# A change to a kernel

A Trainium2 kernel in Tile. Each change is traced through the code before it is run; then its result is given, and at the end why.

## The inputs

From the reference program:

~~~python
D_MODEL = 1024
BATCH = 1
SEQ = 256
DEPTH = 1
N_HEADS = 8
HEAD_DIM = 64
ATTN_WIDTH = N_HEADS * HEAD_DIM
KV_RANK = 128
IDX_HEADS = 8
IDX_DIM = 64
TOPK_MAX = 256
Q_BLOCK = 128
CHUNK = 128
GMLP_GROUPS = 4
GMLP_GROUP_DIM = 128
GMLP_WIDTH = GMLP_GROUPS * GMLP_GROUP_DIM
NUM_BUCKETS = 32
MAX_DISTANCE = 128
N_GROUPS = 4
EXPERTS_PER_GROUP = 8
N_EXPERTS = N_GROUPS * EXPERTS_PER_GROUP
TOP_K_INNER = 2
D_FF_EXPERT = 256
EPS = 1e-6
IN_SIZES = (ATTN_WIDTH, KV_RANK, IDX_HEADS * IDX_DIM, IDX_DIM, IDX_HEADS, GMLP_WIDTH, GMLP_WIDTH, D_MODEL, D_MODEL)
IN_COLS = ATTN_WIDTH + KV_RANK + IDX_HEADS * IDX_DIM + IDX_DIM + IDX_HEADS + 2 * GMLP_WIDTH + 2 * D_MODEL
DEPTH_2 = 2
D_RG = D_MODEL
RG_HEADS = 8
RG_HEAD_DIM = D_RG // RG_HEADS
D_ML = D_MODEL
ML_HEADS = 4
ML_HEAD_DIM = D_ML // ML_HEADS
D_MIX = D_RG + D_ML
D_IN = 2 * D_RG + 3 * D_ML
CONV_WIDTH = 4
RG_C = 8.0
ML_CHUNK = 128
_drawn_inputs = setup_inputs
def setup_inputs(seed=0):
    out = dict(first_inputs(seed))
    for name, value in second_inputs(seed + 1).items():
        if name != "x":
            out[name + "_2"] = value
    return out
def setup_inputs(seed=0):
    import zlib
    import numpy as np
    out = dict(_drawn_inputs(seed))
    spreads = {}
    factors = {'kv_norm_g': 4.859,
     'ln_v_g': 8.0,
     'ln_v_b': 8.0,
     'b_spatial': 8.0,
     'norm2_g': 3.461,
     'router_group_b': 3.947,
     'router_expert_b': 3.647,
     'final_norm_g': 5.505,
     'norm_g_2': 8.0,
     'rg_conv_b_2': 6.334,
     'rg_w_a_2': 3.06,
     'rg_b_a_2': 8.0,
     'rg_b_x_2': 8.0,
     'ml_conv_b_2': 8.0,
     'ml_w_if_2': 8.0,
     'ml_norm_g_2': 8.0,
     'final_g_2': 2.854}
    for name, (base, spread) in spreads.items():
        noise = np.random.default_rng([zlib.crc32(name.encode()), seed]).standard_normal(out[name].shape)
        drawn = base * np.exp(spread * noise) if base else spread * noise
        out[name] = __import__('jax').numpy.asarray(drawn.astype(out[name].dtype))
    for name, factor in factors.items():
        out[name] = (out[name] * factor).astype(out[name].dtype)
    return out
~~~

## The kernel

This version passes the check below. Parts that the changes do not touch are left out, as marked.

~~~python
from contextlib import ExitStack
import numpy as np
import concourse.bass as bass
import concourse.tile as tile
from concourse import mybir
from concourse._compat import with_exitstack
F32 = mybir.dt.float32
F32R = mybir.dt.float32r
I32 = mybir.dt.int32
AF = mybir.ActivationFunctionType
OP = mybir.AluOpType
AX = mybir.AxisListType
P = 128
T = 256
D = 1024
KT = 8
NEXP = 32
CAP = 64
# ... lines 19 to 141 left out
def model(ctx, tc, A, out, dbg=None):
    nc = tc.nc
    V, S, G, TE, SY = nc.vector, nc.scalar, nc.gpsimd, nc.tensor, nc.sync
    cp = ctx.enter_context(tc.tile_pool(name="cp", bufs=1))
    wp = ctx.enter_context(tc.tile_pool(name="wp", bufs=8))
    pp = ctx.enter_context(tc.tile_pool(name="pp", bufs=1, space=bass.MemoryType.PSUM))
    dr = ctx.enter_context(tc.tile_pool(name="dr", bufs=1, space=bass.MemoryType.DRAM))
    uid = [0]
    def nm(s):
        uid[0] += 1
        return f"{s}_{uid[0]}"
    def psum(tag="mm", bufs=4):
        return pp.tile([P, 512], F32, tag=tag, name=nm(tag), bufs=bufs)
    def psum_a():
        return psum("at", 2)
    def psum_t():
        return psum("tp", 2)
    def f32(ap):
        return ap.bitcast(F32)
    def dump(name, ap):
        if dbg is not None and name in dbg:
# ... lines 163 to 167 left out
    SY.dma_start(out=x1[:, 0, :], in_=xr[:, 0, :])
    S.dma_start(out=cst[:, 0:NCFIRST], in_=A["cst"][:, 0:NCFIRST])
    SY.dma_start(out=x1[:, 1, :], in_=xr[:, 1, :])
    S.dma_start(out=vec[:, 0:NFIRST], in_=A["vecs"][:, 0:NFIRST])
# ... lines 172 to 174 left out
    def cc(name):
        o, n = _CST[name]
        return cst[:, o:o + n]
    ident, eps, one, mhalf = cc("ident"), cc("eps"), cc("one"), cc("mhalf")
# ... lines 179 to 181 left out
        SY.dma_start(out=t, in_=A["rows"][0:1, o:o + n].to_broadcast([P, n]))
# ... lines 183 to 185 left out
    V.tensor_scalar(out=onesr, in0=ident, scalar1=0.0, scalar2=1.0, op0=OP.mult, op1=OP.add)
    ones = f32(onesr[:])
    V.tensor_copy(idr, ident[0:4, 0:4])
    def spread(pool, tag, cols, o):
        n = cols.shape[1]
        parts = [pool.tile([P, 4], F32R, tag=f"sp{j}", name=nm("sp"), bufs=2) for j in range(2)]
        V.tensor_copy(parts[0][:, 0:n], cols)
        V.tensor_tensor(out=parts[1][:, 0:n], in0=cols, in1=f32(parts[0][:, 0:n]), op=OP.subtract)
        for j, x in enumerate(parts):
            dg = pool.tile([P, 4, P], F32R, tag=tag, name=nm("dg"), bufs=2)
            G.tensor_tensor(out=dg[:, 0:n], in0=ident.rearrange("p (o t) -> p o t", o=1).to_broadcast([P, n, P]),
                            in1=f32(x[:, 0:n]).rearrange("p (v o) -> p v o", o=1).to_broadcast([P, n, P]), op=OP.mult)
            TE.matmul(o, lhsT=onesr, rhs=dg[:, 0:n].rearrange("p v t -> p (v t)"), start=j == 0, stop=j == 1)
    def wload(src, n, rows=P):
# ... lines 200 to 204 left out
        SY.dma_start(out=v, in_=src)
        return t
    def mm3(o, nk, term, start=True, stop=True, keep=False):
        for k in range(nk):
            lh, ll, rh, rl = term(k)
            pin = tc.keep_in_program_order if keep else lambda r: None
            pin(TE.matmul(o, lhsT=lh, rhs=rh, start=start and k == 0, stop=False))
            pin(TE.matmul(o, lhsT=lh, rhs=rl, start=False, stop=False))
            pin(TE.matmul(o, lhsT=ll, rhs=rh, start=False, stop=stop and k == nk - 1))
    def col_chunk(w, c0, n, kt=KT):
        return wload(w[:, c0:c0 + n].rearrange("(k p) c -> p k c", p=P), kt * n)
    splits = {}
    def split(h, l, src):
        splits[S] = S.activation(out=h, in_=src, func=AF.Copy)
        splits[V] = V.tensor_tensor(out=l, in0=src, in1=f32(h), op=OP.subtract)
    UNIT = 1024
    sp = None
    def split_cols(t, n, w, kt=KT, into=None):
# ... lines 223 to 228 left out
        for k0, c0 in order:
            m = min(w, n - c0)
            h, l = into.pop(0) if into else (sp.tile([P, UNIT], F32R, tag=tag, name=nm(tag)) for tag in ("wh", "wl"))
            hv, lv = (x[:, 0:per * m].rearrange("p (k c) -> p k c", k=per) for x in (h, l))
            src = tv[:, k0:k0 + per, c0:c0 + m]
            split(hv, lv, src)
# ... lines 235 to 246 left out
    def head_scale(i, junk, g2):
        ss, u = sums[:, i], scales[0][:, i, :]
        for n in range(2):
            j = junk[:, 512 * n:512 * n + 512]
            meansq(half(x1, i, n), ss[:, 0, n:n + 1], j, S)
            V.scalar_tensor_tensor(out=j, in0=j, scalar=1.0, in1=g2[n], op0=OP.mult, op1=OP.mult, accum_out=ss[:, 1, n:n + 1])
        V.scalar_tensor_tensor(out=u[:, 0:1], in0=ss[:, 0, 0:1], scalar=EPS, in1=ss[:, 0, 1:2], op0=OP.add, op1=OP.add)
        V.scalar_tensor_tensor(out=u[:, 1:2], in0=u[:, 0:1], scalar=EPS, in1=ss[:, 1, 0:1], op0=OP.mult, op1=OP.add)
        V.tensor_tensor(out=u[:, 1:2], in0=u[:, 1:2], in1=ss[:, 1, 1:2], op=OP.add)
        return rsqrt(u, 0)
    def token_scale(o, acc, j, src, junk, last):
        meansq(src, acc[:, j:j + 1], junk[:, 0:src.shape[1]], S)
        if j == 1:
            r = V.scalar_tensor_tensor(out=o, in0=acc[:, 0:1], scalar=EPS, in1=acc[:, 1:2], op0=OP.add, op1=OP.add)
        elif j:
            r = V.tensor_tensor(out=o, in0=o, in1=acc[:, j:j + 1], op=OP.add)
        if last:
# ... lines 264 to 274 stand in the diff
    def meansq(src, o, junk, eng):
        if eng is S:
            return S.activation(out=junk, in_=src, func=AF.Square, scale=D ** -0.5, accum_out=o)
        else:
            return V.scalar_tensor_tensor(out=junk, in0=src, scalar=1.0 / D, in1=src, op0=OP.mult, op1=OP.mult, accum_out=o)
    def rsqrt(o, e=EPS):
        if e:
            G.tensor_scalar(out=o, in0=o, scalar1=e, scalar2=None, op0=OP.add)
        return G.tensor_tensor(out=o, in0=o, in1=mhalf.to_broadcast(list(o.shape)), op=OP.pow)
    def transpose_to(xn, emit):
        for k2 in range(4):
            pt = psum_a() if k2 % 2 else psum_t()
            for a in range(2):
                k = 2 * k2 + a
                for i in range(2):
                    TE.transpose(pt[:, a * T + i * P:a * T + (i + 1) * P], xn[:, i, k * P:(k + 1) * P], ident)
            for a in range(2):
                emit(2 * k2 + a, pt[:, a * T:(a + 1) * T])
    cact = cp.tile([P, KT], F32, name="cact")
    mods = [cp.tile([P, 16], F32, name=f"mods{l}") for l in range(2)]
# ... lines 295 to 316 stand in the diff
        l, c, a = folds.pop()
        pt = psum_t()
        for j in range(4):
            TE.matmul(pt[:, j:j + 1], lhsT=a[:, j * P:(j + 1) * P], rhs=cc("r32"), start=True, stop=True)
        m = mods[l][:, 4 * c:4 * c + 4]
        V.tensor_tensor(out=m, in0=pt[:, 0:4], in1=vc(f"bad{l}", 4 * c, 4), op=OP.add)
        if c in (2, 3):
            V.scalar_tensor_tensor(out=m, in0=m, scalar=1.0, in1=vc(f"ng{l}", 4 * (c - 2), 4), op0=OP.add, op1=OP.mult)
    lams = [cp.tile([P, 2, 8], F32, name=f"lams{l}") for l in range(2)]
    def lam_consts():
        V.tensor_tensor(out=vc("ng0", 0, 8), in0=vc("ng0", 0, 8), in1=vc("fng", 0, 8), op=OP.mult)
        for l in range(2):
            c8, c9 = lams[l][:, 0], lams[l][:, 1]
            lam = vc(f"lam{l}", 0, 8)
            G.tensor_scalar(out=c8, in0=lam, scalar1=-1.0, scalar2=None, op0=OP.mult)
# ... lines 332 to 344 left out
    for p in range(NP + 1):
        if p < NP:
            gu = [[w[0, 2 * p + q].rearrange("(p k) c -> p k c", k=KT) for w in (A["w_gate"], A["w_up"])] for q in range(2)]
            if p:
                chunks += [(("g", p), [w[:, 4 * hf:4 * hf + 4, :] for w in gu[q]]) for hf in range(2) for q in range(2)]
            else:
                chunks += [(("g", p), [w[:, 2 * j:2 * j + 2, :] for q in range(2) for w in gu[q]]) for j in range(4)]
        if p:
            chunks += [(("d", p - 1), [A["w_down"][0, 2 * (p - 1) + q].rearrange("(f p) c -> p f c", p=P)[:, :, 512 * n:512 * n + 512] for q in range(2)])
# ... lines 354 to 356 left out
    def eload():
# ... lines 358 to 360 left out
        at = nslot[0] % 17
# ... lines 362 to 368 left out
        loaded.setdefault(key, []).append(t)
        o = 0
        for src in parts:
            n = src.shape[1] * src.shape[2]
            tc.keep_in_program_order(SY.dma_start(out=t[:, o:o + n].rearrange("p (a b) -> p a b", a=src.shape[1]), in_=src))
# ... lines 374 to 378 left out
    be = side.enter_context(tc.tile_pool(name="b1e", bufs=1, side="right"))
    with tc.tile_pool(name="b1", bufs=1) as bp, tc.tile_pool(name="sp1", bufs=3) as sp:
# ... lines 381 to 403 left out
        SY.dma_start(out=rb, in_=A["rel_bias"])
        SY.dma_start(out=cs2, in_=A["cst2"])
        SY.dma_start(out=wuk, in_=A["w_uk"][0].rearrange("r h d -> r (h d)"))
        SY.dma_start(out=wuv, in_=A["w_uv"][0].rearrange("r h d -> r (h d)"))
        SY.dma_start(out=cst[:, NCFIRST:], in_=A["cst"][:, NCFIRST:])
        SY.dma_start(out=vec[:, NFIRST:], in_=A["vecs"][:, NFIRST:])
# ... lines 410 to 412 left out
        pt = psum()
# ... lines 414 to 416 left out
        jk = bp.tile([P, 2, D], F32, tag="hl", name="jk")
# ... lines 418 to 429 left out
        hl = bp.tile([P, KT, T], F32R, tag="hl", name="hl")
# ... lines 431 to 437 left out
        pb = psum_t()
        TE.matmul(pb[0:8, 0:256], lhsT=rb, rhs=cs2[:32, 384:640], start=True, stop=True)
        S.activation(out=brow[:, 0:256], in_=pb[0:8, 0:256], func=AF.Copy)
        bd = dr.tile([P, 8, 384], F32, name="bd")
        SY.dma_start(out=bd.rearrange("p h j -> h p j"), in_=brow.rearrange("h (o j) -> h o j", o=1).to_broadcast([8, P, 384]))
# ... lines 443 to 449 left out
        S.activation(out=qiT[:, 0:256], in_=pck[:, 256:512], func=AF.Copy)
        csq = be.tile([P, T], F32, tag="rel", name="csq", bufs=3)
        S.activation(out=csq, in_=pck[:, 0:256], func=AF.Square)
# ... lines 453 to 455 left out
        last = S.activation(out=csd, in_=pms[:, 0:256], func=AF.Sqrt, scale=1.0 / 128, bias=eps)
        with tc.issue_after(last.ins):
            S.activation(out=cact, in_=vc("c", 0, 8), func=AF.Silu)
        V.reciprocal(out=csd, in_=csd)
        ckT = be.tile([P, T], F32, name="ckT")
        V.scalar_tensor_tensor(out=ckT, in0=pck[:, 0:256], scalar=vc("kvg"), in1=csd, op0=OP.mult, op1=OP.mult)
        ps = psum()
        proj(first[1], two(ps))
        S.activation(out=qiT[:, 256:768], in_=ps, func=AF.Copy)
        ps = psum()
        proj(first[2], [(0, 128, ps[:, 0:256]), (128, 72, ps[:72, 256:512])])
        S.activation(out=qiT[:, 768:1024], in_=ps[:, 0:256], func=AF.Copy)
# ... lines 468 to 471 left out
        V.tensor_scalar(out=wiT[64:72, :], in0=ps[64:72, 256:512], scalar1=float(np.float32((8 ** -0.5) * (64 ** -0.5))), scalar2=None, op0=OP.mult)
        wi = be.tile([P, 2, 8], F32, name="wi")
        pt = psum_t()
# ... lines 475 to 478 left out
        for i in range(2):
            n = 128 * (i + 1)
            acc = be.tile([P, n], F32, name=f"acc{i}")
            for j2 in range(2):
                pr = [psum_a(), psum_a()]
# ... lines 484 to 507 left out
        SY.dma_start(out=wsp, in_=A["w_spatial"][0].rearrange("g i j -> i g j"))
# ... lines 509 to 520 left out
        for i in range(2):
            n = 128 * (i + 1)
            s = sc[i]
            for j2 in range(2):
                pr = [psum_a(), psum_a()]
# ... lines 526 to 538 left out
            for h in range(8):
                last = S.activation(out=s[:, h, :], in_=s[:, h, :], func=AF.Exp, bias=mx[:, h:h + 1], accum_out=sm[:, h:h + 1])
# ... lines 541 to 562 left out
        with tc.issue_after(last.ins):
            last = lam_consts()
        side.close()
        we = moe.enter_context(tc.tile_pool(name="we", bufs=5, side="right", reuse_waits="tile"))
        units = [(0, c) for c in range(4)]
# ... lines 568 to 574 left out
        for c in range(2):
            t = col_chunk(w_in, 1736 + 256 * c, 256)
            f = split_cols(t, 256, 256)
            pb = [psum(), psum()]
# ... lines 579 to 602 left out
        G.affine_select(out=wsp, in_=wsp, pattern=[[0, 4], [-1, P]], compare_op=OP.is_ge, fill=0.0, base=0, channel_multiplier=1)
        wsT = ba.tile([P, 512], F32, name="wsT")
        pt = psum_t()
        for g in range(4):
            TE.transpose(pt[:, g * P:(g + 1) * P], wsp[:, g, :], ident)
        S.activation(out=wsT, in_=pt, func=AF.Copy)
# ... lines 609 to 626 left out
        G.tensor_tensor(out=rwv, in0=rwv, in1=vc("n2g", 0, 8).rearrange("p (k o) -> p k o", o=1).to_broadcast([P, KT, 36]), op=OP.mult)
# ... lines 628 to 644 left out
        for q, (w, xh, xl) in enumerate(((A["w_proj_b"][0], gmh, gml), (A["w_proj_a"][0], oh_, ol_))):
            for c in range(2):
                t = wload(w[:, 512 * c:512 * c + 512].rearrange("(k p) c -> p k c", p=P), 2048)
                f = split_cols(t, 512, 256, 4)
                for a2 in range(2):
                    ps = psum()
# ... lines 651 to 657 left out
        mh = bp.tile([P, KT, T], F32R, tag="hh", name="mh")
        ml = bp.tile([P, KT, T], F32R, tag="hl", name="ml")
        for a in range(4):
            s_ = slice(2 * a, 2 * a + 2)
            V.tensor_tensor(out=sg[0][:, s_, :], in0=sg[0][:, s_, :], in1=sg[1][:, s_, :], op=OP.add)
            S.activation(out=mh[:, s_, :], in_=sg[0][:, s_, :], func=AF.Copy)
            V.tensor_tensor(out=ml[:, s_, :], in0=sg[0][:, s_, :], in1=f32(mh[:, s_, :]), op=OP.subtract)
        dump("mergedT", sg[0])
        def out_proj(w, nk, xh, xl, finish, into, between=None, ahead=None, late={}, pieces=1):
            acc = {}
            for i in range(2):
                for n in range(2):
                    m = 512 // (pieces if i and n else 1)
                    for c in range(0, 512, m):
                        acc[i, n, c] = (psum_a() if c else psum())[:, 0:m]
            fs = []
            for k2 in range(nk // 2):
                t = wload(w[k2 * 256:(k2 + 1) * 256, :].rearrange("(k p) c -> p k c", p=P), 2048)
                fs.append(split_cols(t, 1024, 512, 2, into=into() if k2 == nk // 2 - 1 else None))
                if between:
                    between()
                if k2 < nk // 2 - 2:
                    steps = [(2 * k2 + kk, *x) for kk in range(2) for x in acc]
                elif k2 == nk // 2 - 2:
                    before = list(splits.values())
                    continue
                else:
                    steps = [(k, *x) for x in acc for k in range(nk - 4, nk)]
                for k, i, n, c in steps:
                    if ahead and (k, i, n) == (nk - 4, 0, 1):
                        with ExitStack() as st:
                            for x in before:
                                st.enter_context(tc.issue_after(x.ins))
                            ahead()
                    if (k, n, i) in late and not c:
                        late[k, n, i]()
                    ps = acc[i, n, c]
                    mm3(ps, 1, lambda _: (xh(k, i), xl(k, i)) + fs[k // 2](k % 2, 512 * n + c, 512 * n + c + ps.shape[1]),
                        start=k == 0, stop=k == nk - 1, keep=k2 == nk // 2 - 1)
                    if k == nk - 1:
                        finish(i, n, c, ps)
        top.close()
        ro = moe.enter_context(tc.tile_pool(name="ro", bufs=1, side="right", reuse_waits="tile"))
        rbr = row(ro, "rb")
        iota = ro.tile([P, 256], F32, name="iota")
        SY.dma_start(out=iota, in_=A["cst3"])
        r2 = ro.tile([P, 2, 4], F32, name="r2")
        lg = ro.tile([P, 2, 36], F32, name="lg")
        def small(n, name):
            return ro.tile([P, 2, n], F32, name=nm(name))
        prio = cc("prio")
        gmx, gat, gq, pen = small(1, "gmx"), small(4, "gat"), small(1, "gq"), small(4, "pen")
        m8, k8 = small(8, "m8"), small(8, "k8")
        le, tk, key, M, oh1, oh2, ovm = (small(32, x) for x in ("le", "tk", "key", "M", "oh1", "oh2", "ovm"))
        pm, tmp = le, tk
# ... lines 713 to 728 stand in the diff
                r = TE.transpose(pt[:, k * P:(k + 1) * P], x1[:, i, (4 * n + k) * P:(4 * n + k + 1) * P], ident)
                if keep:
                    tc.keep_in_program_order(r)
            V.tensor_copy(h2T[:, i, 4 * n:4 * n + 4, :].rearrange("p k t -> p (k t)"), pt)
        def r_logits(i, n, keep=False):
            if n == 0:
                rlg[i] = psum_a()
            for k in range(4 * n, 4 * n + 4):
                r = TE.matmul(rlg[i][:, 0:36], lhsT=h2T[:, i, k, :], rhs=rwv[:, k, :], start=k == 0, stop=k == KT - 1)
                if keep:
                    tc.keep_in_program_order(r)
            return r
        def r_choice(i):
            V.scalar_tensor_tensor(out=lg[:, i, :], in0=rlg[i][:, 0:36], scalar=r2[:, i, 3:4], in1=rbr, op0=OP.mult, op1=OP.add)
            V.tensor_reduce(out=gmx[:, i, :], in_=lg[:, i, 0:4], axis=AX.X, op=OP.max)
            V.scalar_tensor_tensor(out=gat[:, i, :], in0=lg[:, i, 0:4], scalar=gmx[:, i, :], in1=prio[:, 0:4], op0=OP.is_equal, op1=OP.mult)
            V.tensor_reduce(out=gq[:, i, :], in_=gat[:, i, :], axis=AX.X, op=OP.max)
            V.tensor_scalar(out=pen[:, i, :], in0=gat[:, i, :], scalar1=gq[:, i, :], scalar2=NEG, op0=OP.not_equal, op1=OP.mult)
            V.tensor_tensor(out=le[:, i, :].rearrange("p (g e) -> p g e", g=4), in0=lg[:, i, 4:36].rearrange("p (g e) -> p g e", g=4),
                            in1=pen[:, i, :].rearrange("p (g o) -> p g o", o=1).to_broadcast([P, 4, 8]), op=OP.add)
            V.max(out=m8[:, i, :], in_=le[:, i, :])
            V.scalar_tensor_tensor(out=tk[:, i, :], in0=le[:, i, :], scalar=m8[:, i, 1:2], in1=prio, op0=OP.is_ge, op1=OP.mult)
            V.scalar_tensor_tensor(out=key[:, i, :], in0=le[:, i, :], scalar=m8[:, i, 0:1], in1=tk[:, i, :], op0=OP.is_equal, op1=OP.add)
            V.max(out=k8[:, i, :], in_=key[:, i, :])
# ... lines 753 to 765 stand in the diff
        def fin1(i, n, c, ps):
            nonlocal rlast
            w = ps.shape[1]
            xs = half(x1, i, n)[:, c:c + w]
            V.tensor_tensor(out=xs, in0=xs, in1=ps, op=OP.add)
            jk = bp.tile([P, KT, T], F32, tag="sg0", name=nm("jk")).rearrange("p k t -> p (k t)")
# ... lines 772 to 793 stand in the diff
                self.pg = s4
                if g:
                    self.pg = bp.tile([P, 2, 2], F32, tag="pg", name=nm("pg"), bufs=2)
                    with tc.issue_after(last.ins):
                        V.tensor_scalar(out=self.pg, in0=s4[:, :, 0:2], scalar1=-float(256 * g), scalar2=None, op0=OP.add)
                self.oht = bp.tile([P, 2, 256], F32R, tag="sOH", name=nm("oht"), bufs=2)
# ... lines 800 to 803 left out
        def onehot(g):
            s = Slots(g)
            for i in range(2):
                s.half(i)
# ... lines 808 to 816 stand in the diff
        V.tensor_scalar(out=ngm, in0=gmx, scalar1=-1.0, scalar2=None, op0=OP.mult)
        gex, gsum = small(4, "gex"), small(1, "gsum")
# ... lines 819 to 826 stand in the diff
            V.tensor_tensor(out=ee, in0=m8[:, :, 1:2], in1=m8[:, :, 0:1], op=OP.subtract)
            S.activation(out=ee, in_=ee, func=AF.Exp)
# ... lines 829 to 834 stand in the diff
            xg = [bp.tile([P, KT, P], F32, tag="xg", name=nm("xg"), bufs=3) for _ in range(2)]
            for k2 in range(KT // 2):
                ps = psum()
                for a in range(2):
                    k = 2 * k2 + a
                    n = 0
                    for i in range(2):
                        for part in (h2h, h2l):
                            TE.matmul(ps[:, 256 * a:256 * a + 256], lhsT=part[i][:, k, :], rhs=oht[:, i, :], start=n == 0, stop=n == 3)
                            n += 1
                for q in range(2):
                    for a in range(2):
# ... lines 847 to 850 left out
                        else:
                            S.activation(out=xg[q][:, k, :], in_=o, func=AF.Copy, scale=vc("n2gp", k))
            return xg
        with tc.issue_after(placed.ins):
            xgs = dict(enumerate(gather(oht0)))
        pr = psum_t()
        for i in range(2):
            TE.matmul(pr[:, 0:32], lhsT=ones, rhs=M[:, i, :], start=i == 0, stop=i == 1)
        ovi = bp.tile([1, 1], I32, name="ovi")
        with tc.issue_after(last.ins):
            V.tensor_reduce(out=ovi, in_=pr[0:1, 0:32], axis=AX.X, op=OP.max)
        while folds:
            ada_fold()
        over = nc.values_load(ovi[0:1, 0:1], min_val=0, max_val=2 * T)
        with tc.If(over > CAP):
# ... lines 866 to 868 left out
                V.scalar_tensor_tensor(out=cw[:, i, :], in0=oh2[:, i, :], scalar=s4[:, i, 3:4], in1=tmp[:, i, :], op0=OP.mult, op1=OP.add)
            V.tensor_tensor(out=cw, in0=cw, in1=ovm, op=OP.mult)
            hfT = [bp.tile([P, KT, P], F32, name=nm("hfT"), **at) for at in (dict(tag="xg", bufs=3), dict(tag="bc"))]
            for i in range(2):
# ... lines 873 to 879 stand in the diff
                gus = [psum(), psum()]
# ... lines 881 to 894 stand in the diff
                        TE.transpose(pt[:, f * P:(f + 1) * P], sil[:, f * P:(f + 1) * P], ident)
                    heT = bp.tile([P, T], F32, tag="heT", name=nm("heT"), bufs=2)
                    V.tensor_copy(heT, pt[:, 0:256])
# ... lines 898 to 915 stand in the diff
            wd = loaded["d", pair]
            sil, ohs = hidden.pop(pair)
            pt = psum_t()
            for f in range(2):
                TE.transpose(pt[:, f * P:(f + 1) * P], sil[:, f * P:(f + 1) * P], ident)
            heT = bp.tile([P, T], F32, tag="heT", name=nm("heT"), bufs=2)
            S.activation(out=heT, in_=pt[:, 0:256], func=AF.Copy)
            ys = [(bp if n else ro).tile([P, 2, 512], F32R, tag=f"y{n}", name=nm("ys")) for n in range(2)]
            for n, y in enumerate(ys):
                po = psum()
# ... lines 926 to 929 left out
                S.activation(out=y[:, 0, :], in_=po, func=AF.Copy)
                V.tensor_tensor(out=y[:, 1, :], in0=po, in1=f32(y[:, 0, :]), op=OP.subtract)
            ready.append((ys, ohs))
        def back(then=None):
            ys, ohs = ready.pop()
            for i in range(2):
                for n, y in enumerate(ys):
                    ps = psum()
                    for part in range(2):
                        r = TE.matmul(ps, lhsT=ohs[:, i * P:(i + 1) * P], rhs=y[:, part, :], start=part == 0, stop=part == 1)
# ... lines 940 to 944 left out
        for pair in range(NP):
            eloads(6 * pair + 23)
            ws = loaded["g", pair]
            xg = xgs[pair]
# ... lines 949 to 960 stand in the diff
                    o = q * CAP
                    if pair:
                        w = ws[2 * (k // 4) + q][:].rearrange("p (g k c) -> p g k c", g=2, k=4)[:, :, k % 4, :]
                    else:
                        w = ws[k // 2][:].rearrange("p (q g k c) -> p q g k c", q=2, g=2, k=2)[:, q, :, k % 2, :]
                    r = TE.matmul(gu[64 * q:64 * q + 64, :], lhsT=xg[:, k, o:o + CAP], rhs=w, start=k == 0, stop=k == KT - 1)
# ... lines 967 to 973 stand in the diff
                with tc.issue_after(r.ins) if pair + 1 < NP else ExitStack():
                    back()
            if pair % 2 and pair + 1 < NP:
                xgs[pair + 1], xgs[pair + 2] = gather(onehot((pair + 1) // 2))
# ... lines 978 to 980 left out
        G.tensor_tensor(out=g, in0=g, in1=g, op=OP.mult)
        g2 = [psum_a(), psum_a()]
        for k in range(8):
            TE.matmul(g2[k // 4][:, (k % 4) * P:(k % 4 + 1) * P], lhsT=ident[0:8, k:k + 1].to_broadcast([8, P]), rhs=g, start=True, stop=True)
# ... lines 985 to 988 left out
        last = back(lambda i: i or head_scale(0, jk, g2))
        last = warm(16, last, h2h[0][:, 0:4, :])
        dump("x1m", x1)
    with tc.tile_pool(name="b2", bufs=1, reuse_waits="tile") as bp, tc.tile_pool(name="sp2", bufs=3, reuse_waits="tile") as sp:
# ... lines 993 to 997 left out
        SY.dma_start(out=wif, in_=A["gates"])
        units = []
        def unit():
            if units:
                ada_unit(bp, *units.pop(0))
            else:
                ada_fold()
        class Head:
            def __init__(self, l):
                self.l = l
                self.xn = a8("xn")[:, 0:2 * D].rearrange("p (i d) -> p i d", i=2)
                self.hh, self.hl = fmv(a8("hh", F32R)), fmv(a8("hl", F32R))
                self.pins = [None] * 4
                self.junk = a8("junk")
            def norm(self, *parts):
                r = {}
                for i, n, on in parts or [(i, n, V if n else S) for i in range(2) for n in range(2)]:
                    o, x, u = half(self.xn, i, n), half(x1, i, n), scales[self.l][:, i, 1:2]
                    if on is S:
                        r[0] = S.activation(out=o, in_=x, func=AF.Copy, scale=u)
# ... lines 1018 to 1020 left out
            def transpose(self, i, keep=False):
                self.pt = [psum_t(), psum_a()]
                for k in range(8):
                    r = TE.transpose(self.pt[k // 4][:, k % 4 * P:(k % 4 + 1) * P], self.xn[:, i, k * P:(k + 1) * P], ident)
                    if keep:
                        tc.keep_in_program_order(r)
                self.turned = r
            def evac(self, i):
                m = mods[self.l]
                for k4, pt in enumerate(self.pt):
                    t = self.junk[:, 1024 * i + 512 * k4:1024 * i + 512 * k4 + 512]
                    for k in range(4):
                        kk = 4 * k4 + k
                        o, x = (y[:, k * P:(k + 1) * P] for y in (t, pt))
                        sc, b = m[:, 8 + kk:9 + kk], m[:, kk:kk + 1]
                        if k4:
                            self.pins[0] = S.activation(out=o, in_=x, func=AF.Identity, scale=sc, bias=b)
# ... lines 1038 to 1040 left out
                    h, lo = (x[:, 4 * k4:4 * k4 + 4, i * P:(i + 1) * P] for x in (self.hh, self.hl))
                    if k4:
                        self.pins[0] = S.activation(out=h, in_=t, func=AF.Copy)
                    else:
                        self.pins[1] = V.tensor_copy(h, t)
                    if k4 and self.l and not i:
                        return lambda: V.tensor_tensor(out=lo, in0=t, in1=f32(h), op=OP.subtract)
                    self.pins[2 + k4] = V.tensor_tensor(out=lo, in0=t, in1=f32(h), op=OP.subtract)
# ... lines 1049 to 1052 left out
        head.transpose(0)
        head_scale(1, jk[:, 1024:2048], g2)
        head.evac(0)
        head.norm((1, 0, V), (1, 1, S))
# ... lines 1057 to 1063 stand in the diff
            w_in2 = A["w_in_2"][l]
            dump(f"hT{l}", f32(hhv))
            def tm_product(i, f, after=None):
                o = psum()[:, 0:256]
                for k in range(KT):
                    with tc.issue_after(after.ins) if after and k > 3 else ExitStack():
                        mm3(o, 1, lambda _: (hhv[:, k, i * P:(i + 1) * P], hlv[:, k, i * P:(i + 1) * P]) + f(k, 0, 256),
                            start=k == 0, stop=k == KT - 1)
                return o
            gz0 = bp.tile([P, 2, 256], F32, tag="gz0", name=nm("gz0"))
            for i in range(2):
                S.activation(out=gz0[:, i, :], in_=tm_product(i, heads[l], None if i else head.turned), func=AF.Silu)
            def fm_chunk(c0, evac):
                f = split_cols(col_chunk(w_in2, c0, 256), 256, P)
                ps = psum()
                for a in range(2):
                    mm3(ps[:, 256 * a:256 * a + 256], KT, lambda k: f(k, 128 * a, 128 * a + 128) + (hhv[:, k, :], hlv[:, k, :]))
# ... lines 1081 to 1083 left out
            def padded_chunks(c0, name, wname, bname, out, after=None):
                xv = fmv(a8(name), 259)
                G.memset(xv[:, :, 0:3], 0.0)
                for c in range(4):
                    def ev(ps, c=c):
                        S.activation(out=xv[:, 2 * c:2 * c + 2, 3:259], in_=ps[:].rearrange("p (a t) -> p a t", a=2), func=AF.Copy)
                    if after is None or c > 1:
                        fm_chunk(c0 + 256 * c, ev)
                    else:
                        with ExitStack() as st:
                            for x in after:
# ... lines 1095 to 1097 left out
                    for a in range(2):
                        k = 2 * c + a
                        S.activation(out=o[:, a, :], in_=xv[:, k, 3:259], func=AF.Identity, scale=vc(wname, 24 + k), bias=vc(bname, k))
# ... lines 1101 to 1106 left out
            def xg_out(c):
                ks = slice(2 * c, 2 * c + 2)
                return xg_[:, ks], lambda: split(xgh[:, ks], xgl[:, ks], xg_[:, ks])
            padded_chunks(0, "xr", f"rcw{l}", f"rcb{l}", xg_out, head.pins)
            xch, xcl = fmv(a8("xch", F32R)), fmv(a8("xcl", F32R))
            def xc_out(c):
                t = bp.tile([P, 2, T], F32, tag="wt", name=nm("xc"), bufs=2)
                ks = slice(2 * c, 2 * c + 2)
                def then():
                    og_last[0] = S.activation(out=t, in_=t, func=AF.Silu)
                    split(xch[:, ks], xcl[:, ks], t)
                return t, then
            xm = padded_chunks(2048, "xm", f"mcw{l}", f"mcb{l}", xc_out)
            if l == 0:
                g = wload(A["rows"][0:1, _ROW["fng"][0]:_ROW["fng"][0] + D].to_broadcast([P, D]), D)
                for i in range(2):
                    V.tensor_tensor(out=x1[:, i, :], in0=x1[:, i, :], in1=g[:, 0:D], op=OP.mult)
            c8, c9 = lams[l][:, 0], lams[l][:, 1]
            vv = a8("v")[:, 0:2056].rearrange("p (i h e) -> p i h e", i=2, h=4)
            G.memset(vv[:, :, :, 256:257], 1.0)
            rt, it = fmv(a8("rt")), fmv(a8("it"))
            wr = wp.tile([P, 2048], F32, tag="w", name=nm("w"))
            for q, nmw in enumerate(("rg_w_a_2", "rg_w_x_2")):
# ... lines 1130 to 1239 left out
            def weights():
# ... lines 1241 to 1244 left out
                for h in range(4):
                    pm = psum_t()
                    for j in range(2):
                        TE.matmul(pm[:, 0:256], lhsT=idr[:, h:h + 1].to_broadcast([4, P]), rhs=nMs[j], start=j == 0, stop=j == 1)
                    wt = bp.tile([P, 512], F32, tag="wt", name=nm("wt"), bufs=2)
                    md = bp.tile([P, T], F32, tag="ht", name=nm("md"), bufs=2)
                    V.tensor_tensor(out=md.rearrange("p (i t) -> p i t", i=2), in0=pm[:, 0:256].rearrange("p (i t) -> p i t", i=2),
                                    in1=cc("mdiag").rearrange("p (o t) -> p o t", o=1).to_broadcast([P, 2, P]), op=OP.add)
# ... lines 1253 to 1256 left out
            def outputs():
                for h in range(4):
                    ps = [psum_a(), psum_t()]
# ... lines 1260 to 1268 left out
                    for i in range(2):
# ... lines 1270 to 1272 left out
                        S.activation(out=jt, in_=hv, func=AF.Square, scale=1.0 / 16, accum_out=sq8[:, 2 * h + i:2 * h + i + 1])
# ... lines 1274 to 1278 left out
            mh_, ml_ = a8("mh", F32R), a8("ml", F32R)
            mhv, mlv = fmv(mh_), fmv(ml_)
            def emit_m(k, pt):
                S.activation(out=mhv[:, k, :], in_=pt, func=AF.Copy, scale=vc(f"mlg{l}", k))
                V.scalar_tensor_tensor(out=mlv[:, k, :], in0=pt, scalar=vc(f"mlg{l}", k), in1=f32(mhv[:, k, :]), op0=OP.mult, op1=OP.subtract)
# ... lines 1284 to 1286 left out
            for c, then in enumerate((weights, outputs, lambda: transpose_to(hs, emit_m), lambda: None)):
                def ev(ps, c=c):
                    hs_ = slice(2 * c, 2 * c + 2)
                    t = bp.tile([P, 2, T], F32, tag="wt", name=nm("rz"), bufs=2)
                    S.activation(out=t, in_=ps[:].rearrange("p (a t) -> p a t", a=2), func=AF.Silu)
                    V.tensor_tensor(out=t, in0=t, in1=th[:, hs_], op=OP.mult)
                    S.activation(out=rhv[:, hs_], in_=t, func=AF.Copy)
                    V.tensor_tensor(out=rlv[:, hs_], in0=t, in1=f32(rhv[:, hs_]), op=OP.subtract)
# ... lines 1295 to 1300 left out
                else:
                    first = []
                    fm_chunk(1024, first.append)
# ... lines 1304 to 1307 left out
            o = _ROW[f"bga{l}"][0]
            SY.dma_start(out=gb[:, 0:D], in_=A["rows"][0:1, o:o + D].to_broadcast([P, D]))
            for n in range(2):
                pb = psum_t()
# ... lines 1312 to 1318 stand in the diff
                SY.dma_start(out=gr[:, 0:D], in_=A["rows"][0:1, _ROW["fg"][0]:_ROW["fg"][0] + D].to_broadcast([P, D]))
                fss = bp.tile([P, 2, 4], F32, tag="fss", name=nm("fss"))
            def final(i):
                u = fss[:, i, 3:4]
                for n in range(2):
# ... lines 1324 to 1326 left out
                    else:
                        S.activation(out=xs, in_=xs, func=AF.Copy, scale=u)
                    (S, SY)[n].dma_start(out=orr[:, i, 512 * n:512 * n + 512], in_=xs)
            def fin2(i, n, c, ps):
                w = ps.shape[1]
                cs = slice(512 * n + c, 512 * n + c + w)
                last = n and c + w == 512
# ... lines 1334 to 1340 left out
                if l:
                    token_scale(fss[:, i, 3:4], fss[:, i], n + c // 256, xs, fj, last)
                    V.tensor_tensor(out=xf[:, i, cs], in0=xs, in1=gr[:, cs], op=OP.mult)
                    if last:
                        final(i)
                else:
                    if i and n and not c:
                        head.rest = head.evac(0)
                    r = token_scale(scales[1][:, i, 1:2], sums[:, i].rearrange("p a n -> p (a n)"), n + c // 256, xs, head.junk[:, 1024 * i:], last)
                    if i and last:
                        with tc.issue_after(r.ins):
                            head.rest()
                    if last:
                        head.norm((i, 0, V), (i, 1, S))
            out_proj(A["w_out_2"][l], 16,
# ... lines 1356 to 1362 left out
_RAW = ["x", "w_in", "w_uk", "w_uv", "rel_bias", "w_spatial", "w_proj_a", "w_proj_b", "w_out", "w_gate", "w_up", "w_down",
# ... lines 1364 to 1368 left out
    a["rows"] = pack_rows(i)
    a["gates"] = pack_gates(i)
    a["cst"], a["cst2"], a["cst3"] = constants()
    return a
# ... lines 1373 to 1379 stand in the diff
    with tile.TileContext(nc, schedule_with_timeline_sim=True) as tc:
        model(tc, aps, out)
    r = run_bass_kernel_spmd(nc, [{f"in_{k}": v for k, v in arrays.items()}], core_ids=[0])
    return r.results[0]["out_0"]
~~~

## The check

Each version is built for the chip and then run in the instruction-level simulator with its race detector on. The run must end, and the outputs must be finite and agree with the reference within bounds. A version can fail by a data race, a semaphore race, a deadlock, NaN or inf, wrong values, a read of memory that it has not written, or a refusal by the build. The simulator fills memory that was never written with NaN and refuses most reads of bytes that still belong to an earlier tile. Tile gives a tile its slot at its first write; tiles of one tag take their slots in the order in which the code first writes them, while other ready work may be reordered; a deadlock over slots is found when the kernel is built.

## Change 1, to the kernel above

~~~diff
--- before.py
+++ after.py
@@ -264,11 +264,13 @@
             rsqrt(o, 0)
             return r
     heads = {}
-    def warm(n, after, x):
+    def warm(n, after, x, keep=False):
         pt = psum_t()
         with tc.issue_after(after.ins):
             for _ in range(n):
                 r = TE.matmul(pt, lhsT=onesr, rhs=x, start=True, stop=True)
+                if keep:
+                    tc.keep_in_program_order(r)
         return r
     def head_load(l):
         heads[l] = split_cols(col_chunk(A["w_in_2"][l], 4096, 256), 256, 256, into=wtiles())
@@ -295,22 +297,28 @@
     def ada_load(l, c):
         return [wload(A["w_ada_2"][l][hf * 512:(hf + 1) * 512, c * 512:(c + 1) * 512].rearrange("(k p) c -> p k c", p=P), 2048) for hf in range(2)]
     def ada_unit(pool, l, c, ws=None, a=None):
+        acc = psum()
+        for hf, w in enumerate(ws or ada_load(l, c)):
+            r = ada_mm(acc, w, hf)
+        if ws is None:
+            ada_fold()
+        ada_end(pool, l, c, acc, a)
+        return r
+    def ada_mm(acc, w, hf, pin=lambda r: r):
+        for k in range(4):
+            r = pin(TE.matmul(acc[32 * k:32 * k + 32, :], lhsT=cact[:, hf * 4 + k:hf * 4 + k + 1].to_broadcast([P, 32]), rhs=w[:, k * 512:(k + 1) * 512],
+                              start=hf == 0, stop=hf == 1))
+        return r
+    def ada_end(pool, l, c, acc, a=None):
         if a is None:
             a = pool.tile([P, 512], F32, tag="ada", name=nm("ada"), bufs=2)
-        acc = psum()
-        for hf, w in enumerate(ws or ada_load(l, c)):
-            for k in range(4):
-                r = TE.matmul(acc[32 * k:32 * k + 32, :], lhsT=cact[:, hf * 4 + k:hf * 4 + k + 1].to_broadcast([P, 32]), rhs=w[:, k * 512:(k + 1) * 512],
-                              start=hf == 0, stop=hf == 1)
         S.activation(out=a, in_=acc, func=AF.Copy)
-        if ws is None:
-            ada_fold()
         if c < 4:
             folds.append((l, c, a))
         else:
             gates.append(a)
-        return r
     folds, gates = [], []
+    nexts = [(1, c) for c in range(4)]
     def ada_fold():
         if not folds:
             return
@@ -713,16 +721,12 @@
         s4 = ro.tile([P, 2, 4], F32, name="s4")
         h2T = bp.tile([P, 2, KT, P], F32, tag="sg1", name="h2T")
         rlg, rank, rlast = {}, {}, None
-        h2h, h2l, h2 = {}, {}, {}
+        h2h, h2l = ([ro.tile([P, KT, P], F32R, name=f"h2{x}{i}") for i in range(2)] for x in "hl")
         def x1k(i):
             return x1[:, i, :].rearrange("t (p k) -> t k p", k=KT)
-        def r_tokens(i, pool):
-            h2[i] = pool.tile([P, D], F32, tag=f"y{i}", name=nm("h2"))
-            h2h[i], h2l[i] = (pool.tile([P, KT, P], F32R, name=f"h2{x}{i}") for x in "hl")
-            h2k = h2[i].rearrange("t (k p) -> t k p", k=KT)
-            S.activation(out=h2h[i], in_=x1k(i), func=AF.Copy, scale=r2[:, i, 3:4])
-            S.activation(out=h2k, in_=x1k(i), func=AF.Copy, scale=r2[:, i, 3:4])
-            V.tensor_tensor(out=h2l[i], in0=h2k, in1=f32(h2h[i][:]), op=OP.subtract)
+        def r_tokens(i, n):
+            c = slice(64 * n, 64 * n + 64)
+            split(h2h[i][:, :, c], h2l[i][:, :, c], x1k(i)[:, :, c])
         def r_transpose(i, n, keep=False):
             pt = psum_t()
             for k in range(4):
@@ -753,13 +757,18 @@
             V.tensor_scalar(out=M[:, i, :], in0=key[:, i, :], scalar1=k8[:, i, 1:2], scalar2=None, op0=OP.is_ge)
             for j, oh in enumerate((oh1, oh2)):
                 V.tensor_scalar(out=oh[:, i, :], in0=key[:, i, :], scalar1=k8[:, i, j:j + 1], scalar2=None, op0=OP.is_equal)
-        def r_place(i):
+        def r_over(i):
+            V.scalar_tensor_tensor(out=ovm[:, i, :], in0=rank[i][:, 0:32], scalar=float(CAP), in1=M[:, i, :], op0=OP.is_ge, op1=OP.mult)
+        def r_place(i, keep=False):
             pr = rank[i] = psum_a()
+            pin = tc.keep_in_program_order if keep else lambda r: r
             if i:
-                TE.matmul(pr[:, 0:32], lhsT=ones, rhs=M[:, 0, :], start=True, stop=False)
-            last = TE.matmul(pr[:, 0:32], lhsT=cc("upper"), rhs=M[:, i, :], start=not i, stop=True)
+                pin(TE.matmul(pr[:, 0:32], lhsT=ones, rhs=M[:, 0, :], start=True, stop=False))
+            last = pin(TE.matmul(pr[:, 0:32], lhsT=cc("upper"), rhs=M[:, i, :], start=not i, stop=True))
             V.tensor_tensor(out=pm[:, i, :], in0=pr[:, 0:32], in1=cc("base"), op=OP.add)
             V.scalar_tensor_tensor(out=pm[:, i, :], in0=pr[:, 0:32], scalar=float(CAP), in1=pm[:, i, :], op0=OP.is_lt, op1=OP.mult)
+            if not i:
+                r_over(0)
             for j, oh in enumerate((oh1, oh2)):
                 V.scalar_tensor_tensor(out=tmp[:, i, :], in0=pm[:, i, :], scalar=1.0, in1=oh[:, i, :], op0=OP.mult, op1=OP.mult, accum_out=s4[:, i, j:j + 1])
             return last
@@ -772,22 +781,40 @@
             token_scale(r2[:, i, 3:4], r2[:, i], n + c // 256, xs, jk, n and c + w == 512)
             if (i, n) == (1, 0):
                 r_choice(0)
-                r_tokens(0, ro)
+            if not i:
+                r_tokens(0, n)
+            if i and n and c == 0:
+                r_tokens(1, 0)
             if i and n and c + w == 512:
-                r_transpose(1, 1)
-                rlast = r_logits(1, 1)
-                r_place(0)
+                pin = tc.keep_in_program_order
+                a = [psum(), psum()]
+                ada_mm(a[0], aws[0][0], 0, pin)
+                r_transpose(1, 1, True)
+                ada_mm(a[0], aws[0][1], 1, pin)
+                rlast = r_logits(1, 1, True)
+                for hf in range(2):
+                    ada_mm(a[1], aws[1][hf], hf, pin)
+                r_choice(1)
+                r_tokens(1, 1)
+                for j in range(2):
+                    ada_end(ro, *nexts.pop(0), a[j])
         late = {(6, 0, 1): lambda: [r_transpose(0, n, True) for n in range(2)],
                 (7, 0, 1): lambda: [r_logits(0, n, True) for n in range(2)],
+                (4, 1, 1): lambda: r_place(0, True),
                 (6, 1, 1): lambda: r_transpose(1, 0, True),
                 (7, 1, 1): lambda: r_logits(1, 0, True)}
+        aws = []
+        def between():
+            if len(splits_done) == 3:
+                aws.extend(ada_load(*u) for u in nexts[:2])
+            splits_done.append(0)
+        splits_done = []
         def into1():
             return [tuple(t4(tag, nm("wo"), F32R) for tag in tags) for tags in (("qT", "qiT"), ("KT", "Vt"))]
-        out_proj(A["w_out"][0], 8, lambda k, i: mh[:, k, i * P:(i + 1) * P], lambda k, i: ml[:, k, i * P:(i + 1) * P], fin1, into1, late=late, pieces=2)
+        out_proj(A["w_out"][0], 8, lambda k, i: mh[:, k, i * P:(i + 1) * P], lambda k, i: ml[:, k, i * P:(i + 1) * P], fin1, into1, between, late=late, pieces=2)
         dump("x1", x1)
     with moe, tc.tile_pool(name="mo", bufs=1, reuse_waits="tile") as bp:
         mo = bp
-        r_tokens(1, bp)
         eloads(17)
         class Slots:
             def __init__(self, g):
@@ -808,9 +835,9 @@
             return s.oht
         slots = Slots(0)
         slots.half(0)
-        warm(6, rlast, h2h[0][:, 0:4, :])
-        r_choice(1)
-        last = r_place(1)
+        warm(4, rlast, h2h[0][:, 0:4, :], True)
+        last = r_place(1, True)
+        warm(6, rlast, h2h[0][:, 0:4, :], True)
         oht0 = slots.oht
         placed, last = last, slots.half(1)
         ngm = small(1, "ngm")
@@ -819,8 +846,7 @@
         for i in range(2):
             S.activation(out=gex[:, i, :], in_=lg[:, i, 0:4], func=AF.Exp, bias=ngm[:, i, :], accum_out=gsum[:, i, :])
         with tc.issue_after(last.ins):
-            for i in range(2):
-                V.scalar_tensor_tensor(out=ovm[:, i, :], in0=rank[i][:, 0:32], scalar=float(CAP), in1=M[:, i, :], op0=OP.is_ge, op1=OP.mult)
+            r_over(1)
             gw = small(1, "gw")
             V.reciprocal(out=gw, in_=gsum)
             ee = small(1, "ee")
@@ -829,6 +855,7 @@
             den = small(1, "den")
             V.tensor_scalar(out=den, in0=ee, scalar1=1.0, scalar2=None, op0=OP.add)
             V.reciprocal(out=den, in_=den)
+            V.tensor_tensor(out=gw, in0=gw, in1=r2[:, :, 3:4], op=OP.mult)
             V.tensor_tensor(out=s4[:, :, 2:3], in0=gw, in1=den, op=OP.mult)
             V.tensor_tensor(out=s4[:, :, 3:4], in0=s4[:, :, 2:3], in1=ee, op=OP.mult)
         def gather(oht):
@@ -873,7 +900,7 @@
                 for k4 in range(2):
                     pt = psum_t()
                     for k in range(4):
-                        TE.transpose(pt[:, k * P:(k + 1) * P], h2[i][:, (4 * k4 + k) * P:(4 * k4 + k + 1) * P], ident)
+                        TE.transpose(pt[:, k * P:(k + 1) * P], x1k(i)[:, 4 * k4 + k, :], ident)
                     for k in range(4):
                         V.tensor_scalar(out=hfT[i][:, 4 * k4 + k, :], in0=pt[:, k * P:(k + 1) * P], scalar1=vc("n2gp", 4 * k4 + k), scalar2=None, op0=OP.mult)
             for e in range(NEXP):
@@ -881,14 +908,14 @@
                 for g, w in enumerate((A["w_gate"], A["w_up"])):
                     for kq in range(4):
                         wf = bp.tile([P, 2, FF], F32, tag="sOH", name=nm("wf"), bufs=2)
-                        G.dma_start(out=wf, in_=w[0, e].rearrange("(p k) c -> p k c", k=KT)[:, 2 * kq:2 * kq + 2, :])
+                        SY.dma_start(out=wf, in_=w[0, e].rearrange("(p k) c -> p k c", k=KT)[:, 2 * kq:2 * kq + 2, :])
                         for i in range(2):
                             for k in (2 * kq, 2 * kq + 1):
                                 TE.matmul(gus[i][:, 256 * g:256 * g + 256], lhsT=hfT[i][:, k, :], rhs=wf[:, k % 2, :], start=k == 0, stop=k == KT - 1)
                 heTs = []
                 for i, gu in enumerate(gus):
                     sil = bp.tile([P, T], F32, tag="sil", name=nm("sil"), bufs=2)
-                    S.activation(out=sil, in_=gu[:, 0:256], func=AF.Silu)
+                    S.activation(out=sil, in_=gu[:, 0:256], func=AF.Silu, scale=r2[:, i, 3:4])
                     V.scalar_tensor_tensor(out=sil, in0=gu[:, 256:512], scalar=cw[:, i, e:e + 1], in1=sil, op0=OP.mult, op1=OP.mult)
                     pt = psum_t()
                     for f in range(2):
@@ -898,18 +925,21 @@
                     heTs.append(heT)
                 for n in range(4):
                     wf = bp.tile([P, 2, 256], F32, tag="sOH", name=nm("wf"), bufs=2)
-                    G.dma_start(out=wf, in_=A["w_down"][0, e].rearrange("(f p) c -> p f c", p=P)[:, :, 256 * n:256 * n + 256])
+                    SY.dma_start(out=wf, in_=A["w_down"][0, e].rearrange("(f p) c -> p f c", p=P)[:, :, 256 * n:256 * n + 256])
                     for i in range(2):
                         po = psum()
                         for f in range(2):
                             TE.matmul(po[:, 0:256], lhsT=heTs[i][:, f * P:(f + 1) * P], rhs=wf[:, f, :], start=f == 0, stop=f == 1)
                         xs = x1[:, i, 256 * n:256 * n + 256]
                         V.tensor_tensor(out=xs, in0=xs, in1=po[:, 0:256], op=OP.add)
-        bc = bp.tile([P, 4, T], F32, name="bc")
+        bc = bp.tile([P, 5, T], F32, name="bc")
         for i in range(2):
             pb = psum_t()
             spread(bp, "sOH", s4[:, i, :], pb)
-            S.activation(out=bc[:, :, i * P:(i + 1) * P], in_=pb[:].rearrange("p (v t) -> p v t", v=4), func=AF.Copy)
+            S.activation(out=bc[:, 0:4, i * P:(i + 1) * P], in_=pb[:].rearrange("p (v t) -> p v t", v=4), func=AF.Copy)
+        pb = psum_t()
+        spread(bp, "sOH", r2[:, :, 3], pb[:, 0:256])
+        S.activation(out=bc[:, 4, :], in_=pb[:, 0:256], func=AF.Copy)
         hidden = {}
         ready = []
         def down(pair):
@@ -949,12 +979,13 @@
             slot = cc("slot")[:, pair:pair + 1]
             oa = bp.tile([P, T], F32, tag="oa", name=nm("oa"))
             ohs = bp.tile([P, T], F32R, tag="ohs", name=nm("ohs"), bufs=3)
-            wsl = bp.tile([P, 2], F32, tag="wsl", name=nm("wsl"), bufs=2)
+            wsl = bp.tile([P, 3], F32, tag="wsl", name=nm("wsl"), bufs=2)
             for j in range(2):
                 V.scalar_tensor_tensor(out=oa, in0=bc[:, j, :], scalar=slot, in1=bc[:, 2 + j, :], op0=OP.is_equal, op1=OP.mult, accum_out=wsl[:, j:j + 1])
             V.tensor_tensor(out=wsl[:, 0:1], in0=wsl[:, 0:1], in1=wsl[:, 1:2], op=OP.add)
             V.tensor_scalar(out=oa, in0=bc[:, 0, :], scalar1=slot, scalar2=None, op0=OP.is_equal)
             V.scalar_tensor_tensor(out=ohs, in0=bc[:, 1, :], scalar=slot, in1=oa, op0=OP.is_equal, op1=OP.add)
+            V.scalar_tensor_tensor(out=oa, in0=f32(ohs[:]), scalar=1.0, in1=bc[:, 4, :], op0=OP.mult, op1=OP.mult, accum_out=wsl[:, 2:3])
             gu = psum_a()
             for k in range(KT):
                 for q in range(2):
@@ -967,7 +998,7 @@
                     if pair < 2 and k + q:
                         tc.keep_in_program_order(r)
             sil = bp.tile([P, T], F32, tag="sil", name=nm("sil"), bufs=2)
-            S.activation(out=sil, in_=gu[:, 0:256], func=AF.Silu)
+            S.activation(out=sil, in_=gu[:, 0:256], func=AF.Silu, scale=wsl[:, 2:3])
             V.scalar_tensor_tensor(out=sil, in0=gu[:, 256:512], scalar=wsl[:, 0:1], in1=sil, op0=OP.mult, op1=OP.mult)
             hidden[pair] = sil, ohs
             if pair > 1:
@@ -1057,7 +1088,7 @@
         head.transpose(1)
         head.evac(1)
         with tc.issue_after(last.ins):
-            ada_unit(bp, 1, 0)
+            ada_unit(bp, *nexts.pop(0))
         for l in range(_L2):
             hhv, hlv, su = head.hh, head.hl, scales[l]
             units += [(l, 4), (l, 5)]
@@ -1312,7 +1343,7 @@
                 TE.matmul(pb, lhsT=cc("r32").to_broadcast([P, P]), rhs=gates.pop(0), start=True, stop=True)
                 V.tensor_tensor(out=gb[:, 512 * n:512 * n + 512], in0=pb, in1=gb[:, 512 * n:512 * n + 512], op=OP.add)
             if l == 0:
-                units += [(1, 1), (1, 2), (1, 3)]
+                units += nexts
                 head = Head(1)
             else:
                 gr, fj, xf = a8("gr"), a8("fj"), a8("xf")[:, 0:2 * D].rearrange("p (i d) -> p i d", i=2)
@@ -1373,7 +1404,7 @@
 def kernel(**inputs):
     import concourse.bacc as bacc
     from concourse.bass_utils import run_bass_kernel_spmd
-    nc = bacc.Bacc("TRN2", target_bir_lowering=False, num_devices=1)
+    nc = bacc.Bacc("TRN2", target_bir_lowering=False, num_devices=1, dynamic_dma_scratch_size=1024)
     arrays = prepare(inputs)
     aps = {k: nc.dram_tensor(f"in_{k}", v.shape, mybir.dt.from_np(v.dtype), kind="ExternalInput").ap() for k, v in arrays.items()}
     out = nc.dram_tensor("out_0", (1, T, D), F32, kind="ExternalOutput").ap()
~~~

### Trace

1. Hunks in order.
- `warm` gains `keep`.
- `ada_unit` is split into `ada_mm` and `ada_end`, and a list `nexts` is added.
- `h2h`/`h2l` become four `ro` tiles [P,8,128] F32R, and `h2` disappears. `r_tokens(i, n)` splits raw `x1`.
- `r_over` is new, and `r_place` gains `keep` and calls `r_over(0)`.
- `fin1` gains two "mm" tiles and pinned ada matmuls, with `r_choice(1)` and `r_tokens` moved into it. `late` gains (4,1,1), and `between` loads four "w" tiles.
- In `mo`, the warm and place order changes, and `gw` is multiplied by `r2`.
- The overflow branch uses `x1k`, SY DMAs and a scaled Silu.
- `bc` has 5 rows and `wsl` 3 columns.
- In b2, the units come from `nexts`.
- The DMA scratch is set to 1024.

2. `ada_unit`. Old order: matmuls, activation, fold, append. New order: matmuls, `ada_fold()`, `ada_end`. The fold pops an older entry in both, because the append comes last. `ada_mm` writes `acc[32k:32k+32, :]` with `start=hf == 0`. The Trainium skill's PSUM page says first_mm clears the bank on only the quadrants written. Four k in four quadrants therefore keep their own groups, and hf=1 accumulates into each. This closes.

3. `r_tokens` indices. `x1k(i)` maps column p*8+k to [k,p]. For n=0, p 0..63 covers columns 0..511; for n=1, p 64..127 covers 512..1023.
- fin1(0,0) and fin1(0,1) call n=0 and n=1 after their own add into `xs`.
- For i=1, n=0 is split in fin1(1,1,c=0), with half 0 finished in fin1(1,0). n=1 is split in fin1(1,1,c=256), after both 256-wide pieces.
- All 128 p of all four tiles are written before `gather`. `warm` reads `h2h[0][:, 0:4, :]`, complete after fin1(0,1).

4. Tile names. Could h2h0 and h2h1 share one slot? They carry different names, `h2{x}{i}`, as `mods{l}` does in the `bufs=1` pool with both tiles live. They are four slots.

5. The "at" banks (2). With pieces=2, `acc[1,1,256]` is an "at" tile first written at k=0 (slot A) and held until the last fin1.
- `r_logits(0,0)` at (7,0,1) takes B. Its reader `r_choice(0)` is emitted in fin1(1,0), before (4,1,1).
- `r_place(0, True)` at (4,1,1) then takes B for `rank[0]`.
- `r_logits(1,0)` at (7,1,1) needs a slot while A is still live. Is `rank[0]` still held? Its readers are the two `pm` lines and `r_over(0)`, all emitted within `r_place(0)`. The old late read in `mo` is gone, since `r_over(1)` is the only one there. B is released by Vector work that depends only on earlier matmuls, so no cycle forms.
- `rank[1]` comes in `mo`, after `acc[1,1,256]` was read by fin1. This closes.

6. The keys of `late`. The test is `(k, n, i) in late and not c`. Block (1,1,0) runs k=4 (r_place), 5, 6 (transpose), 7 (logits). `M[:,0]` is written by `r_choice(0)` in fin1(1,0). `r_choice(0)` needs `r2[:,0,3:4]`, complete in fin1(0,1).

7. The "mm" banks (4). The four c=0 accumulators fill them. `a = [psum(), psum()]` is first written in the last fin1. By then accumulators (0,0) and (0,1) have been read by their fin1, so two slots are free. The pinned order is ada half 0, transpose, ada half 1, logits, then the second unit. The ada matmuls need weights already queued, and the transpose and the logits after it need `x1` half 1, complete with this fin1's add. No later instruction is awaited.

8. The "w" slots (8). `between` runs for k2=0..3, and `len(splits_done) == 3` holds only on the fourth, before the last steps. `aws` then has two entries of two tiles, matching `aws[0][0]`, `aws[0][1]` and `aws[1][hf]`. The w_out tiles are released by their splits. Expert loads that reuse such slots come after, in `eloads(17)`, and wait on ada matmuls already emitted.

9. `ada_end(ro, *nexts.pop(0), a[j])` expands to (ro, 1, c, acc=a[j]), so `a` is None and an "ada" tile is made in `ro`. Two units use two bufs. `while folds` in `mo` folds both, writing mods[1] columns 0..7. b2 pops (1,2); `units += nexts` adds (1,3). Each c of layer 1 is done once, and c=2 and 3 still get the `ng1` line.

10. `keep_in_program_order` as a value. `last = pin(TE.matmul(...))` in `r_place(1, True)` later supplies `placed.ins`. Does the method return its argument? The printed passing code never uses its return, and the method is not printed. This remains open, with `lambda r: r` showing only the intent. It would be a build failure if it returned None.

11. Scaling algebra. The gathered x is now unscaled by r. The gate becomes Silu(scale=wsl[:,2]). The up factor is wsl[:,0], from s4 columns 2 and 3, which now carry r through `gw * r2[:, :, 3:4]`, shapes [P,2,1] both. Column 3 is column 2 times `ee`, so r enters once. `wsl[:,2]` sums `ohs * bc[:,4]`, a one-hot row against r per token, which gives r of that slot's token; an empty slot gives 0 and Silu(0)=0. Result: silu(r·g)·(r·u)·w, as before.

12. `bc[:,4]`. `spread` gets cols [P,2], n=2. The rhs is [P,256] and the output `pb[:, 0:256]`, in order i*128+t, matching `bc[:, 4, :]`. Row 4 is written before the pair loop reads it. The hi and lo parts keep r accurate. `oa` is overwritten on Vector after `ohs` consumed it, and Tile orders that. A per-partition scale pointer is legal for ScalarE.

13. Overflow branch. Old `h2[:, k*P:(k+1)*P]` held x·r at [k,p]; `x1k(i)[:, k, :]` is the same without r. `hfT` is built for both i before `x1` accumulates. Silu has `scale=r2[:, i, 3:4]`, and `cw` carries r through s4. The hfT tile under tag "bc" is 4096 B against 5120 for bc, so the slot takes the maximum.

14. Space. `ro` gains 2×4096 for h2h1 and h2l1 plus 2×2048 for ada, 12288 B. The skill's SBUF page gives 16 KiB of descriptor scratch; 1024 leaves 15360 B more, above 12288. In `mo`, h2h1/h2l1 leave (8192) and bc adds 1024. The visible GpSimd DMAs, the users of that scratch, move to SY, which is HWDGE. Other GpSimd DMAs in left-out lines cannot be ruled out.

15. `mo` order. `slots.half(0)` reads s4 of i=0 from `r_place(0)`. warm(4), place(1) and warm(6) are pinned in emitted order, and place(1) needs M of both i, written in fin1. `half(1)` follows. `r_over(1)` follows `rank[1]`, and `ovm` is complete before the If.

16. Weighing. No fault follows from the printed lines. The riskiest new access is `rank[0]` taking the second "at" bank ahead of `rlg[1]` while `acc[1,1,256]` is live; it is closed by `r_over(0)` inside `r_place`. The remaining doubts are the return value in step 10 and the small scratch. The forecast is that the version will pass.

Verdict before the run: it passes the check (chance of passing: 80 in 100).

### Result

The version passed the check. It also gave the right result on a Trainium2 chip.

## Why change 1 passed

A near version deadlocked:

~~~text
DeadlockException: Deadlock detected!
Tile at_299_2186 (needed by I-2187, InstMatmult from kernel.py::741) is waiting for a slot of tag 'at' of pool 'pp' (bufs=2); all of that tag's slots are held by at_262_1971, at_297_2165.
If the tiles on a line above must be live at the same time, raise bufs= for their tag or give some of them another tag.
  line 1408, in kernel: with tile.TileContext(nc, schedule_with_timeline_sim=True) as tc:
~~~

From that version to this one:

~~~diff
--- before.py
+++ after.py
@@ -758,4 +758,6 @@
             for j, oh in enumerate((oh1, oh2)):
                 V.tensor_scalar(out=oh[:, i, :], in0=key[:, i, :], scalar1=k8[:, i, j:j + 1], scalar2=None, op0=OP.is_equal)
+        def r_over(i):
+            V.scalar_tensor_tensor(out=ovm[:, i, :], in0=rank[i][:, 0:32], scalar=float(CAP), in1=M[:, i, :], op0=OP.is_ge, op1=OP.mult)
         def r_place(i, keep=False):
             pr = rank[i] = psum_a()
@@ -766,4 +768,6 @@
             V.tensor_tensor(out=pm[:, i, :], in0=pr[:, 0:32], in1=cc("base"), op=OP.add)
             V.scalar_tensor_tensor(out=pm[:, i, :], in0=pr[:, 0:32], scalar=float(CAP), in1=pm[:, i, :], op0=OP.is_lt, op1=OP.mult)
+            if not i:
+                r_over(0)
             for j, oh in enumerate((oh1, oh2)):
                 V.scalar_tensor_tensor(out=tmp[:, i, :], in0=pm[:, i, :], scalar=1.0, in1=oh[:, i, :], op0=OP.mult, op1=OP.mult, accum_out=s4[:, i, j:j + 1])
@@ -843,6 +847,5 @@
             S.activation(out=gex[:, i, :], in_=lg[:, i, 0:4], func=AF.Exp, bias=ngm[:, i, :], accum_out=gsum[:, i, :])
         with tc.issue_after(last.ins):
-            for i in range(2):
-                V.scalar_tensor_tensor(out=ovm[:, i, :], in0=rank[i][:, 0:32], scalar=float(CAP), in1=M[:, i, :], op0=OP.is_ge, op1=OP.mult)
+            r_over(1)
             gw = small(1, "gw")
             V.reciprocal(out=gw, in_=gsum)
~~~

The tightest place is the PSUM tag "at", with `bufs=2`. With `pieces=2`, `acc[1,1,256]` takes one bank at k=0 and keeps it until the last `fin1`. The new `late` entry `(4, 1, 1): lambda: r_place(0, True)` puts `rank[0]` in the other. At `(7, 1, 1)`, `r_logits(1, 0, True)` needs a bank for `rlg[1]`, so `rank[0]` must be finished with by then.

`if not i: r_over(0)` inside `r_place` ensures that. The two `pm` lines and the `ovm` line are the only readers, all stand there, and they depend on earlier matmuls only.

The near version kept the `ovm` line for both i in the later block after `slots.half(1)`. Its message says that at_299_2186 waits for a slot of 'at' while at_262_1971 and at_297_2165 hold both. These are likely `rlg[1]`, `acc[1,1,256]` and `rank[0]`. The late reader is issued after `slots.half(1)`, which needs `rlg[1]` through `r_choice(1)` and `r_place(1)`, and the pinned `r_logits(1, 0, True)` stands before the last output matmuls, so neither bank could come free.

The rule comes from the message: all slots of the tag were held by tiles not yet released. That build gave no program. The present version passed in the simulator and, separately, on a chip.

The trace in hindsight. The forecast was right. Step 5 decided it: it counted the two "at" banks, found `acc[1,1,256]` still live, listed the readers of `rank[0]`, and closed on `r_over(0)` inside `r_place`. Step 16 named the same access. 

The pass settles step 10: `last = pin(...)` must yield something with `.ins`, since `placed.ins` was used. It also settles that the 12288 B growth in step 14 built and that the scratch of 1024 sufficed for this run; the step had left other GpSimd DMAs open because of left-out lines. Step 8's order of expert loads rested partly on left-out lines of `eload`; step 7's bank count did not.

To carry over. When a helper that takes a slot is moved earlier among pinned matmuls, list every reader of its tile and, where no other slot of that tag can come free, check that none of them depends on the next tile of that tag or on work issued behind it, counting tiles held throughout.
